# A change to a kernel

A Trainium2 kernel in Tile. Each change is traced through the code before it is run; then its result is given, and at the end why.

## The inputs

From the reference program:

~~~python
D_MODEL = 1024
BATCH = 1
SEQ = 512
DEPTH = 1
DEC_BATCH = 8
DEC_SEQ = 1
PAST_LEN = 4096
PAGE_SIZE = 128
RET_HEADS = 4
RET_DK = 128
RET_DV = 128
GDN_HEADS = 4
GDN_DK = 128
GDN_DV = 128
CONV_W = 4
D_FF = 2816
CHUNK = 64
ROPE_BASE = 10000.0
EPS = 1e-6
RET_QK = RET_HEADS * RET_DK
RET_V = RET_HEADS * RET_DV
GDN_QK = GDN_HEADS * GDN_DK
GDN_V = GDN_HEADS * GDN_DV
CONV_DIM = 2 * GDN_QK + GDN_V
SPLITS = (RET_QK, RET_QK, RET_V, RET_V, CONV_DIM, GDN_V, GDN_HEADS, GDN_HEADS, D_MODEL, D_MODEL)
D_IN = sum(SPLITS)
kernel_name = "hybrid_retention_gdn_macaron_step"
_drawn_inputs = setup_inputs
def setup_inputs(seed: int = 0) -> dict:
    key = jax.random.key(seed)
    ks = iter(jax.random.split(key, 40))
    f32 = jnp.float32
    L = DEPTH
    def nrm(shape, scale):
        return scale * jax.random.normal(next(ks), shape, f32)
    def gain(n):
        return 1.0 + nrm((L, n), 0.02)
    return {
        "x_prompt": nrm((BATCH, SEQ, D_MODEL), 1.0),
        "x_sample": nrm((DEC_BATCH, DEC_SEQ, D_MODEL), 1.0),
        "state_ret": nrm((L, DEC_BATCH, RET_HEADS, RET_DK, RET_DV), 0.1),
        "state_gdn": nrm((L, DEC_BATCH, GDN_HEADS, GDN_DK, GDN_DV), 0.1),
        "state_conv": nrm((L, DEC_BATCH, CONV_W - 1, CONV_DIM), 1.0),
        "ffn1_pre_g": gain(D_MODEL),
        "ffn1_post_g": gain(D_MODEL),
        "ffn1_w_gate": nrm((L, D_MODEL, D_FF), D_MODEL ** -0.5),
        "ffn1_w_up": nrm((L, D_MODEL, D_FF), D_MODEL ** -0.5),
        "ffn1_w_down": nrm((L, D_FF, D_MODEL), D_FF ** -0.5),
        "mix_pre_g": gain(D_MODEL),
        "mix_post_g": gain(D_MODEL),
        "w_in": nrm((L, D_MODEL, D_IN), D_MODEL ** -0.5),
        "ret_norm_g": gain(RET_V),
        "gdn_conv_w": nrm((L, CONV_W, CONV_DIM), CONV_W ** -0.5),
        "gdn_a_log": jnp.log(jax.random.uniform(next(ks), (L, GDN_HEADS), f32, 1.0, 16.0)),
        "gdn_dt_bias": nrm((L, GDN_HEADS), 0.5),
        "gdn_norm_g": gain(GDN_DV),
        "w_ret_branch": nrm((L, RET_V, D_MODEL), RET_V ** -0.5),
        "w_gdn_branch": nrm((L, GDN_V, D_MODEL), GDN_V ** -0.5),
        "w_out": nrm((L, D_MODEL, D_MODEL), D_MODEL ** -0.5),
        "ffn2_pre_g": gain(D_MODEL),
        "ffn2_post_g": gain(D_MODEL),
        "ffn2_w_gate": nrm((L, D_MODEL, D_FF), D_MODEL ** -0.5),
        "ffn2_w_up": nrm((L, D_MODEL, D_FF), D_MODEL ** -0.5),
        "ffn2_w_down": nrm((L, D_FF, D_MODEL), D_FF ** -0.5),
    }
def setup_inputs(seed=0):
    import zlib
    import numpy as np
    out = dict(_drawn_inputs(seed))
    spreads = {}
    factors = {'ffn1_post_g': 3.809,
     'mix_post_g': 10.763,
     'ret_norm_g': 19.582,
     'gdn_norm_g': 25.565,
     'ffn2_pre_g': 17.769,
     'ffn2_post_g': 34.286}
    for name, (base, spread) in spreads.items():
        noise = np.random.default_rng([zlib.crc32(name.encode()), seed]).standard_normal(out[name].shape)
        drawn = base * np.exp(spread * noise) if base else spread * noise
        out[name] = __import__('jax').numpy.asarray(drawn.astype(out[name].dtype))
    for name, factor in factors.items():
        out[name] = (out[name] * factor).astype(out[name].dtype)
    return out
~~~

## The kernel

This version passes the check below. Parts that the changes do not touch are left out, as marked.

~~~python
import numpy as np
import concourse.bass as bass
import concourse.tile as tile
from concourse import mybir
from contextlib import ExitStack
F32 = mybir.dt.float32
F32R = mybir.dt.float32r
AF = mybir.ActivationFunctionType
ALU = mybir.AluOpType
AX = mybir.AxisListType
PSUM = bass.MemoryType.PSUM
DRAM = bass.MemoryType.DRAM
P = 128
D = 1024
KD = D // P
SEQ = 512
DEC = 8
TOK = SEQ + DEC
FF = 2816
KF = FF // P
H = 4
NCH = SEQ // P
CONV_W = 4
PAST = 4096
EPS = 1e-6
DK_SCALE = 128 ** -0.5
HC = TOK // 2
HALVES = ((0, HC), (HC, HC))
PIECES, PW = 4, HC // 4
KH = KD // 2
PAD = CONV_W - 1
TURN = 48
WARM = 9
RAW_BUFS, SPLIT_BUFS, AHEAD = 2, 9, 2
SUM_LAG = 6
SLOTS = 68
PLAIN = {1: 2, 2: 3}
SPLIT_H = 10
V_G1PRE, V_G1POST, V_MPRE, V_MPOST, V_G2PRE, V_G2POST = 0, 8, 16, 24, 32, 40
V_RNORM, V_GNORM, V_CONV, V_ALOG, V_DT = 48, 52, 53, 101, 105
V_COLS = 109
RQ, RK, RV, RG, CQ, CK, CV, GZ, GR, GG, GAB = range(11)
def proj_order():
    order = [(GAB, 0)]
    for group in ((CK, CQ, CV), (RQ, RK, RV), (RG,), (GZ,)):
        order += [(kind, h) for h in range(H) for kind in group]
    for kind in (GR, GG):
        order += [(kind, m) for m in range(KD)]
    return order
# ... lines 50 to 65 left out
SEVEN = ((0, "B11", 0), (2, "T3", 1), (0, "T2", 3), (2, "T4", 4), (1, "B21", 5), (0, "T1", 6), (0, "B22", 9))
def stream(first):
    at = []
    for m in range(first, KF):
        for i, (_, _, place) in enumerate(SEVEN):
            if m == KF - 1 and i == 4:
                place = 6.5
            at.append((7 * m + place, m, i))
    return [(m, i) for _, m, i in sorted(at)]
class Kernel:
    def __init__(self, ctx, tc, a):
        self.tc, self.nc, self.a = tc, tc.nc, a
        nc = tc.nc
        pool = lambda name, **kw: ctx.enter_context(tc.tile_pool(name=name, **kw))
        self.cpool = pool("const", bufs=1)
        self.big = pool("big", bufs=SLOTS)
        self.raw = pool("raw", bufs=RAW_BUFS)
        self.whl = pool("whl", bufs=SPLIT_BUFS)
        self.wk = pool("wk", bufs=2)
        self.sm = pool("small", bufs=8)
        self.ps = pool("ps", bufs=8, space=PSUM)
        self.dram = pool("scratch", bufs=1, space=DRAM)
        self.n = 0
        self.unit_list = units()
        self.group, g, pairs = [], -1, {}
        for u in self.unit_list:
            if u[0] != "seven":
                g += 1
                self.group.append(g)
                continue
            if u[1:3] not in pairs:
                g += 1
                pairs[u[1:3]] = g
            self.group.append(pairs[u[1:3]])
        self.group.append(g + 1)
        self.first_of = {}
        for j, g in enumerate(self.group):
            self.first_of.setdefault(g, j)
        kinds = [u[0] for u in self.unit_list]
        self.on_pool = {kinds.index("win") + n for n in (3, 4)} | {kinds.index("gu2") + 3}
        self.urgent = {kinds.index("win") + 2, kinds.index("gu2") + 2}
        self.loaded = {}
        self.split_done = {}
        self.raw_next = self.split_next = self.use_next = 0
        self.slots_used = 0
        self.freed = []
        self.sums_due = []
        self.hold_sums = True
        self.rooted = False
        self.ahead = 0
        self.tasks = []
        self.share_split = False
        self.hold = False
        self.now = 0
    def spawn(self, gen):
        self.tasks.append([self.now, gen])
    def tick(self):
        self.now += 1
        self.add_sums()
        self.prefetch()
        for t in list(self.tasks):
            if t[0] <= self.now:
                try:
                    t[0] = self.now + (next(t[1]) or 1)
                except StopIteration:
                    self.tasks.remove(t)
    def finish(self):
        while self.tasks:
            self.tick()
    def name(self, s):
        self.n += 1
        return f"{s}_{self.n}"
    def slot(self, name, shape=(P, TOK), dt=F32):
        return self.big.tile(list(shape), dt, tag="b", name=self.name(name))
    def work(self, tag, n):
        bufs = {"t": 2, "s": 2, "u": 3, "v": 1, "q": 2, "c": 1}.get(tag, 1)
        return self.wk.tile([P, n], F32, tag=tag, name=self.name(tag), bufs=bufs)
    def small(self, name, shape):
        return self.sm.tile(list(shape), F32, tag="s", name=self.name(name))
    def const(self, name, shape):
        return self.cpool.tile(list(shape), F32, name=self.name(name))
    def bank(self, name):
        return self.ps.tile([P, 512], F32, tag="p", name=self.name(name))
    def dbank(self, name, n):
        return self.bank(name)[:, 0:n]
    def load_to(self, j):
        nc, a = self.nc, self.a
        while self.raw_next < min(self.group[min(j, len(self.unit_list))] + RAW_BUFS, self.group[-1]):
            u = self.unit_list[self.first_of[self.raw_next]]
            if u[0] == "seven":
                w, m = a[f"gu{u[1]}"], u[2]
                t = self.raw.tile([P, KD, P], F32, tag="raw", name=self.name("raw"))
                s1, s3, a22 = (self.slot(x, (P, KH, P)) for x in ("s1", "s3", "a22"))
                nc.sync.dma_start(out=t, in_=w[2 * m])
                nc.sync.dma_start(out=s1, in_=w[2 * m + 1, :, 0:KH])
                nc.sync.dma_start(out=s3, in_=w[2 * m, :, 0:KH])
                nc.sync.dma_start(out=a22, in_=w[2 * m + 1, :, KH:KD])
                self.sums_due.append((self.now + SUM_LAG, self.raw_next, s1, w[2 * m + 1, :, KH:KD]))
                self.sums_due.append((self.now + SUM_LAG, self.raw_next, s3, w[2 * m + 1, :, 0:KH]))
                t = [t[:, 0:KH], s3, None, a22, t[:, KH:KD], s1, None]
            else:
                kind, m, k0, k1 = u
                t = self.raw.tile([P, k1 - k0, P], F32, tag="raw", name=self.name("raw"))
                nc.sync.dma_start(out=t, in_=a[kind][m, :, k0:k1, :])
            self.loaded[self.raw_next] = t
            self.raw_next += 1
    def add_sums(self, upto=-1):
        while self.sums_due and (self.sums_due[0][0] <= self.now and not self.hold_sums or self.sums_due[0][1] <= upto):
            _, _, out, term = self.sums_due.pop(0)
            self.nc.gpsimd.dma_start(out=out, in_=term, accum_op=ALU.add)
    def cost(self, j):
        return 1 if self.unit_list[j][0] == "seven" else 2
    def prefetch(self, force=False, most=9):
        if self.hold and not force:
            return
        free = SPLIT_BUFS + sum(1 for t in self.freed if force or t + 2 <= self.now)
        last = self.split_next + most
        while self.split_next < min(last, len(self.unit_list)):
            j = self.split_next
            seven = self.cost(j) == 1
            if j >= self.use_next + (8 if seven and self.ahead else self.ahead) or self.slots_used + self.cost(j) > free:
                break
            if seven:
                self.split_seven(j)
            else:
                nk = self.unit_list[j][3] - self.unit_list[j][2]
                self.split(j, [slice(z, z + 2) for z in range(0, nk, 2)] if j in self.urgent else [slice(0, nk)])
            self.load_to(self.split_next)
    def started(self, j):
        self.split_next += 1
        self.slots_used += self.cost(j)
    def split(self, j, parts):
        if j not in self.split_done:
            self.load_to(j)
            nk = self.unit_list[j][3] - self.unit_list[j][2]
            self.split_done[j] = tuple(self.whl.tile([P, nk, P], F32R, tag="w", name=self.name("w" + t)) for t in ("hi", "lo"))
            self.started(j)
        t = self.loaded[self.group[j]]
        hi, lo = self.split_done[j]
        eng = self.nc.gpsimd if j in self.on_pool or self.share_split and j % 2 else self.nc.vector
        for ks in parts:
            self.nc.scalar.copy(hi[:, ks], t[:, ks])
            eng.tensor_tensor(lo[:, ks], t[:, ks], hi[:, ks].bitcast(F32), ALU.subtract)
    def split_seven(self, j):
        nc = self.nc
        self.load_to(j)
        i = self.unit_list[j][3]
        t = self.loaded[self.group[j]]
        if i:
            self.add_sums(self.group[j])
        s2, s4 = 2, 6
        if i == s2:
            t[s2] = self.slot("s2", (P, KH, P))
            nc.vector.scalar_tensor_tensor(out=t[s2], in0=t[5], scalar=-1.0, in1=t[0], op0=ALU.mult, op1=ALU.subtract)
        w = self.whl.tile([P, 2, KH, P], F32R, tag="w", name=self.name("w7"))
        self.split_done[j] = (w[:, 0], w[:, 1])
        self.started(j)
        nc.scalar.copy(w[:, 0], t[i])
        nc.vector.tensor_tensor(w[:, 1], t[i], w[:, 0].bitcast(F32), ALU.subtract)
        if i == 4:
            t[s4] = self.slot("s4", (P, KH, P))
            nc.vector.tensor_tensor(t[s4], t[4], t[s2], ALU.subtract)
    def next_unit(self):
        i = self.use_next
        self.use_next += 1
        self.prefetch()
        if i not in self.split_done:
            self.prefetch(True)
        return self.split_done.pop(i)
    def release(self, n=2):
        self.freed += [self.now] * n
    def passes(self, w, k, xhl, ps, first, last, more=False):
        hi, lo = w
        xh, xl = xhl
        mm = self.nc.tensor.matmul
        mm(ps, hi[:, k, :], xh, start=first, stop=False, skip_group_check=more)
        mm(ps, hi[:, k, :], xl, start=False, stop=False, skip_group_check=more)
        mm(ps, lo[:, k, :], xh, start=False, stop=last, skip_group_check=more)
    def product(self, ws, xs, name, release=1):
        ps = [self.dbank(name, n) for _, n in HALVES]
        steps = [(w, i, k) for w, ks in ws for i, k in enumerate(ks)]
        last = len(steps) - 1
        for s, (w, i, k) in enumerate(steps):
            for hf in range(2):
                while len(xs[hf]) <= k:
                    self.tick()
                self.passes(w, i, xs[hf][k], ps[hf], s == 0, s == last)
            if s == last or steps[s + 1][0] is not w:
                self.release(2 * release)
            self.tick()
        return ps
    def staged(self, jobs, size, xs, name, done, by_k):
        count = 0
        steps = [None] * len(jobs)
        for hf in range(2):
            n = HALVES[hf][1]
            ps = [None] * len(jobs)
            order = [(j, s) for j in range(len(jobs)) for s in range(size)]
            if by_k:
                order = [(j, s) for s in range(size) for j in range(len(jobs))]
            for j, s in order:
                if steps[j] is None:
                    steps[j] = [(w, i, k) for w, ks in jobs[j]() for i, k in enumerate(ks)]
                w, i, k = steps[j][s]
                while len(xs[hf]) <= k:
                    self.tick()
                if ps[j] is None:
                    ps[j] = self.dbank(name, n)
                last = s == size - 1
                self.passes(w, i, xs[hf][k], ps[j], s == 0, last)
                if hf and (last or steps[j][s + 1][0] is not w):
                    self.release()
                count += 1
                if count % 2 == 0:
                    self.tick()
                if last:
                    done(j, hf, ps[j])
    def root(self, ps, n, scale, plus=None):
        m = self.small("ms", [P, n])
        if plus is None:
            self.nc.vector.tensor_scalar(m[0:PW], ps[0:PW, 0:n], scale, EPS, ALU.mult, ALU.add)
        else:
            self.nc.vector.scalar_tensor_tensor(out=m[0:PW], in0=ps[0:PW, 0:n], scalar=scale, in1=plus, op0=ALU.mult, op1=ALU.add)
        r = self.small("rs", [P, n])
        self.nc.gpsimd.tensor_tensor(r[0:PW], m[0:PW], self.mhalf[0:PW].to_broadcast([PW, n]), ALU.pow)
        return m, r
    def sums(self, ps, acc, n):
        for c in range(n):
            self.nc.tensor.matmul(ps[0:PW, c : c + 1], acc[:, c * PW : (c + 1) * PW], self.ones[:, 0:1], start=True, stop=True)
    def spread(self, r):
        pb = self.bank("rb")
        for c in range(PIECES):
            self.nc.tensor.matmul(
                pb[:, c * PW : (c + 1) * PW], r[0:PW, c : c + 1].to_broadcast([PW, P]), self.ident[0:PW, 0:PW], start=True, stop=True
            )
        return pb[:, 0:HC]
    def rstd(self, acc, scale, wait, plus):
        ps = self.bank("ss")
        self.sums(ps, acc, PIECES)
        _, r = self.root(ps, PIECES, scale, plus)
        yield wait
        return self.spread(r)
    def split_x(self, k, hf, gcol):
        nc = self.nc
        c0, n = HALVES[hf]
        x = self.x[k][:, c0 : c0 + n]
        g = self.vec[:, gcol + k : gcol + k + 1]
        t = self.slot("xhl", (P, 2, n), F32R)
        hi, lo = t[:, 0], t[:, 1]
        nc.scalar.activation(hi, x, AF.Copy, scale=g)
        nc.vector.scalar_tensor_tensor(out=lo, in0=x, scalar=g, in1=hi.bitcast(F32), op0=ALU.mult, op1=ALU.subtract)
        return hi, lo
    def square_sum(self, acc, src, hf, first, eng):
        nc = self.nc
        n = HALVES[hf][1]
        if first:
            nc.scalar.activation(acc, src, AF.Square)
        else:
            sq = self.work("s", n)
            nc.scalar.activation(sq, src, AF.Square)
            eng.tensor_tensor(acc, acc, sq, ALU.add)
    def square(self, k, hf, eng):
        c0, n = HALVES[hf]
        x, out = self.x[k][:, c0 : c0 + n], self.sq[k][:, c0 : c0 + n]
        if eng is self.nc.scalar:
            eng.activation(out, x, AF.Square)
        else:
            eng.tensor_tensor(out, x, x, ALU.mult)
    def pre_rms(self, xs, r, plus):
        nc = self.nc
        self.sq = sq = [self.slot("sq") for _ in range(KD)]
        for hf, (c0, n) in enumerate(HALVES):
            cs = slice(c0, c0 + n)
            for k in range(KD):
                while len(xs[hf]) <= k:
                    yield 1
                self.square(k, hf, nc.scalar)
            if hf:
                self.prefetch(True, 1)
            for k in range(1, KD):
                nc.vector.tensor_tensor(sq[0][:, cs], sq[0][:, cs], sq[k][:, cs], ALU.add)
        yield 2
        yield from self.inverse_rms(sq[0], r, plus)
        self.hold = False
    def inverse_rms(self, acc, r, plus):
        nc = self.nc
        ps = self.bank("ss")
        self.sums(ps, acc, 2 * PIECES)
        m, s = self.root(ps, 2 * PIECES, 1.0 / D)
        if plus is not None:
            nc.vector.tensor_scalar(plus[0:PW], m[0:PW], EPS, None, ALU.mult)
        self.rooted = True
        yield 2
        out = self.wk.tile([P, TOK], F32, tag="rb", name=self.name("rb"), bufs=1)
        for hf, (c0, n) in enumerate(HALVES):
            pb = self.spread(s[:, hf * PIECES : (hf + 1) * PIECES])
            if hf:
                nc.vector.tensor_copy(out[:, c0 : c0 + n], pb)
            else:
                nc.scalar.copy(out[:, c0 : c0 + n], pb)
        for hf, (c0, n) in enumerate(HALVES):
            r[hf] = out[:, c0 : c0 + n]
        self.hold_sums = False
    def post(self, y, acc, hf, gnext, xs, r, plus, plus_next):
        nc = self.nc
        c0, n = HALVES[hf]
        cs = slice(c0, c0 + n)
        self.hold = self.hold_sums = gnext is not None
        yield 1
        r2 = yield from self.rstd(acc, 1.0 / D, 2 if gnext is None else 3, plus and plus[0:PW, hf * PIECES : (hf + 1) * PIECES])
        if gnext is None:
            r2s = self.work("u", n)
            nc.scalar.copy(r2s, r2)
            ts = []
            for i in range(KD + 1):
                if i < KD:
                    alone = i in (1, 4)
                    ts.append(self.slot("t", (P, n)))
                    (nc.gpsimd if alone else nc.vector).tensor_tensor(ts[i], y[i][:, cs], r2s if alone else r2, ALU.mult)
                if i:
                    k = i - 1
                    xk = self.x[k][:, cs]
                    (nc.gpsimd if k in (1, 4, 6) else nc.vector).tensor_tensor(xk, xk, ts[k], ALU.add)
                    nc.sync.dma_start(out=self.a["yT"][:, k, cs], in_=xk)
                yield 1
            return
        if not hf:
            self.rooted = False
            self.spawn(self.pre_rms(xs, r, plus_next))
        lag = 2
        for k in range(KD + lag):
            if k < KD:
                t = self.work("t", n)
                nc.vector.tensor_tensor(t, y[k][:, cs], r2, ALU.mult)
                xk = self.x[k][:, cs]
                nc.gpsimd.tensor_tensor(xk, xk, t, ALU.add)
            if k >= lag:
                xs[hf].append(self.split_x(k - lag, hf, gnext))
            yield 1
    def down(self, xin, pieces, gpost, gnext, held, plus=None, plus_next=None, x_from=None):
        nc = self.nc
        y = []
        acc = [self.work(f"acc{hf}", HC) for hf in range(2)]
        xs, r = [[], []], [None, None]
        def evac(d, hf, ps):
            if len(y) <= d:
                y.append(self.slot("y"))
            c0, n = HALVES[hf]
            self.square_sum(acc[hf], ps, hf, d == 0, nc.vector)
            nc.vector.tensor_scalar(y[d][:, c0 : c0 + n], ps, gpost[:, d : d + 1], None, ALU.mult)
            if d == KD - 1:
                self.spawn(self.post(y, acc[hf], hf, gnext, xs, r, plus, plus_next))
        def job():
            ws, k = [], 0
            for cnt in pieces:
                ws.append((self.next_unit(), range(k, k + cnt)))
                k += cnt
            return ws
        for d in range(KD - held):
            if d == 2 and x_from is not None:
                self.x = [self.slot("x") for _ in range(KD)]
                for k in range(KD):
                    nc.sync.dma_start(out=self.x[k], in_=x_from[:, k, :])
            ps = self.product(job(), xin, "dn")
            for hf in range(2):
                evac(d, hf, ps[hf])
        self.staged([job] * held, sum(pieces), xin, "dn", lambda j, hf, ps: evac(KD - held + j, hf, ps), False)
        return xs, r
    def two_first(self, xs, name, by_k):
        banks = [[None, None], [None, None]]
        early = self.slot("early")
        def done(j, hf, ps):
            if j == 0:
                c0, n = HALVES[hf]
                self.nc.scalar.copy(early[:, c0 : c0 + n], ps)
                ps = early[:, c0 : c0 + n]
            banks[j][hf] = ps
        self.staged([lambda: [(self.next_unit(), range(KD))]] * 2, KD, xs, name, done, by_k)
        return banks
    def token_factors(self, xs, gcol, F):
        nc = self.nc
        while len(xs[1]) < KD or not self.rooted:
            yield 1
        tt, stt = nc.vector.tensor_tensor, nc.vector.scalar_tensor_tensor
        for k in range(KH):
            x1, x2 = self.x[k], self.x[k + KH]
            x11, x12, x21, x22 = x1[:, 0:HC], x1[:, HC:TOK], x2[:, 0:HC], x2[:, HC:TOK]
            g1, g2 = (self.vec[:, gcol + z : gcol + z + 1] for z in (k, k + KH))
            ta, tb = self.slot("ta", (P, 2, HC)), self.slot("tb", (P, 2, HC))
            d = self.slot("xd", (P, 2, HC))
            nc.scalar.activation(d[:, 0], x22, AF.Copy, scale=g2)
            tt(d[:, 1], x11, x12, ALU.subtract)
            stt(out=ta[:, 1], in0=x12, scalar=g1, in1=d[:, 0], op0=ALU.mult, op1=ALU.subtract)
            nc.scalar.activation(ta[:, 0], d[:, 1], AF.Copy, scale=g1)
            stt(out=tb[:, 0], in0=x11, scalar=g1, in1=ta[:, 1], op0=ALU.mult, op1=ALU.subtract)
            stt(out=tb[:, 1], in0=x21, scalar=g2, in1=tb[:, 0], op0=ALU.mult, op1=ALU.subtract)
            yield 1
            for t, names in ((ta, ("T1", "T3")), (tb, ("T2", "T4"))):
                hi, lo = self.slot("th", (P, 2, HC), F32R), self.slot("tl", (P, 2, HC), F32R)
                nc.scalar.copy(hi, t)
                tt(lo, t, hi.bitcast(F32), ALU.subtract)
                for z in range(2):
                    F[names[z]].append((hi[:, z], lo[:, z]))
            F["B11"].append(xs[0][k])
            F["B21"].append(xs[0][k + KH])
            F["B22"].append(xs[1][k + KH])
            yield 2
    def seven(self, F, name, banks, i):
        b, tokens, _ = SEVEN[i]
        w = self.next_unit()
# ... lines 476 to 485 left out
    def ffn(self, plain, xs, r, gpre, gpost, gnext, plus, plus_next, x_from):
# ... lines 487 to 490 left out
        F = {x: [] for x in ("B11", "B21", "B22", "T1", "T2", "T3", "T4")}
        def split_h(h):
            hh = self.slot("hh", (P, TOK), F32R)
            hl = self.slot("hl", (P, TOK), F32R)
            nc.scalar.copy(hh, h)
            yield 1
            tt(hl, h, hh.bitcast(F32), ALU.subtract)
            for hf, (c0, n) in enumerate(HALVES):
                hx[hf].append((hh[:, c0 : c0 + n], hl[:, c0 : c0 + n]))
        def hidden(pg, pu):
            h = self.slot("h")
            while r[0] is None or r[1] is None:
                yield 1
            ts = [self.work("t", HC) for _ in range(2)]
            for hf in range(2):
                tt(ts[hf], pg[hf], r[hf], ALU.mult)
            yield 1
            ss = [self.work("s", HC) for _ in range(2)]
            for hf in range(2):
                nc.scalar.activation(ss[hf], ts[hf], AF.Silu)
            yield 1
            for hf, (c0, n) in enumerate(HALVES):
                tt(h[:, c0 : c0 + n], pu[hf], ss[hf], ALU.mult)
            yield 2
            yield from split_h(h)
        def pair(m):
# ... lines 517 to 545 left out
            def first(t):
                yield 1
                s = self.work("s", HC)
                nc.scalar.activation(s, t, AF.Silu)
                yield 1
                tt(h[:, 0:HC], v["c21"], s, ALU.mult)
            def second(t):
                yield 1
                s = self.work("s", HC)
                nc.scalar.activation(s, t, AF.Silu)
                yield 1
                tt(h[:, HC:TOK], v["c22"], s, ALU.mult)
                if m < SPLIT_H:
                    yield 1
                    yield from split_h(h)
                else:
                    hs.append(h)
            return banks, at
        self.spawn(self.token_factors(xs, gpre, F))
        self.spawn(hidden(*self.two_first(xs, "g", True)))
        for m in range(1, plain):
            pg = self.product([(self.next_unit(), range(KD))], xs, "g")
            pu = self.product([(self.next_unit(), range(KD))], xs, "u")
            self.spawn(hidden(pg, pu))
        while r[0] is None or r[1] is None:
            self.tick()
        pairs = {}
        for m, i in stream(plain):
            if m not in pairs:
                pairs[m] = pair(m)
            banks, at = pairs[m]
            self.seven(F, "sv", banks, i)
            at(i)
        def late():
            while len(hx[1]) < SPLIT_H or len(hs) < KF - SPLIT_H:
                yield 1
            for h in hs:
                yield from split_h(h)
                yield 1
        self.spawn(late())
        return self.down(hx, (8, 7, 7), gpost, gnext, 1, plus, plus_next, x_from)
    def run(self):
        nc, a = self.nc, self.a
        c = self.cpool
        warm = c.tile([P, 1], F32, name="warm")
        nc.gpsimd.memset(warm, 0.0)
        nc.scalar.activation(warm, warm, AF.Silu)
        self.vec = c.tile([P, V_COLS], F32, name="vec")
        nc.sync.dma_start(out=self.vec, in_=a["vec"])
        self.x = [self.slot("x") for _ in range(KD)]
        self.ones = c.tile([P, P], F32, name="ones")
        nc.gpsimd.memset(self.ones, 1.0)
        self.mhalf = c.tile([P, 1], F32, name="mhalf")
        nc.gpsimd.memset(self.mhalf, -0.5)
        ps = self.bank("warm")
# ... lines 601 to 605 left out
        self.cst = c.tile([P, 3, P], F32, name="cst")
        nc.sync.dma_start(out=self.cst, in_=a["cst"])
        self.ident, self.triu, self.negm = (self.cst[:, i, :] for i in range(3))
        self.gh = c.tile([P, 16], F32, name="gh")
# ... lines 610 to 612 left out
        xs, r = [[], []], [None, None]
# ... lines 614 to 618 left out
        self.split(2, [slice(0, KD)])
        self.sq = [self.slot("sq") for _ in range(KD)]
        for hf, (sq_eng, add_eng) in enumerate(((nc.gpsimd, nc.gpsimd), (nc.scalar, nc.vector))):
            c0, n = HALVES[hf]
            acc = self.sq[0][:, c0 : c0 + n]
            for k in range(KD):
                self.square(k, hf, sq_eng)
                if k:
                    add_eng.tensor_tensor(acc, acc, self.sq[k][:, c0 : c0 + n], ALU.add)
        self.ahead = AHEAD
        def begin():
            yield 12
            yield from self.inverse_rms(self.sq[0], r, plus1)
        self.spawn(begin())
        xs, r = self.ffn(PLAIN[1], xs, r, V_G1PRE, self.gh[:, 0:8], V_MPRE, plus1, None, a["xT"])
        xs, r = self.mixer(xs, r, plus2)
        x2 = self.dram.tile([P, KD, TOK], F32, name="x2")
        def keep():
            while len(xs[1]) < KD or r[1] is None:
                yield 1
            for k in range(KD):
                nc.sync.dma_start(out=x2[:, k, :], in_=self.x[k])
                yield 1
# ... lines 642 to 644 left out
    def load_first(self):
        nc, a = self.nc, self.a
        t = self.raw.tile([P, KD, P], F32, tag="raw", name=self.name("raw"))
        self.loaded[0] = t
        self.raw_next = 1
        for k in range(0, KD, 2):
            ks = slice(k, k + 2)
            nc.sync.dma_start(out=t[:, ks], in_=a["gu1"][0, :, ks, :])
            for z in (k, k + 1):
                nc.sync.dma_start(out=self.x[z][:, 0:HC], in_=a["xT"][:, z, 0:HC])
        self.load_to(0)
    def evac_r(self, out, ps, r, off=0):
        for hf, (c0, n) in enumerate(HALVES):
            self.nc.vector.tensor_tensor(out[:, off + c0 : off + c0 + n], ps[hf], r[hf], ALU.mult)
    def mixer(self, xs, r, plus_next):
# ... lines 660 to 662 left out
        self.kcol = c.tile([P, H], F32, name="kcol")
        nc.sync.dma_start(out=self.kcol, in_=a["ret_col"])
        def positions():
            self.cos = sl("cos", (P, TOK))
            self.sin = sl("sin", (P, TOK))
            nc.sync.dma_start(out=self.cos, in_=a["rope"][:, 0, :])
            nc.sync.dma_start(out=self.sin, in_=a["rope"][:, 1, :])
            self.dT = sl("dT", (P, H, P))
            nc.sync.dma_start(out=self.dT, in_=a["ret_d"])
            self.grow = sl("grow", (P, H, P))
            nc.sync.dma_start(out=self.grow, in_=a["ret_row"])
            yield 8
            for hf, (c0, n) in enumerate(HALVES):
                for t in (self.cos, self.sin):
                    nc.gpsimd.tensor_tensor(t[:, c0 : c0 + n], t[:, c0 : c0 + n], r[hf], ALU.mult)
# ... lines 678 to 681 left out
        self.cprm = c.tile([P, 12, PAD], F32, name="cprm")
        self.rdec = c.tile([P, 3, H, DEC], F32, name="rdec")
        self.go, self.ro = [None] * H, [None] * H
        self.ohl, self.oparts, self.sgd = {}, {}, {}
        self.on_dec_r = c.tile([P, H, DEC], F32, name="on_dec_r")
        self.on_dec_g = c.tile([P, H, DEC], F32, name="on_dec_g")
        self.turn = 0
        self.gcol = None
        self.dec_done = set()
        tiles, gate, lead = {}, {}, {}
        def project(kind, h):
            if kind == GAB:
                lead[GAB, 0], lead[CK, 0] = self.two_first(xs, "p", True)
                return
            if (kind, h) == (CK, 0):
                return
            ps = self.product([(self.next_unit(), range(KD))], xs, "p")
            if lead:
                lead[kind, h] = ps
                if len(lead) < 4:
                    return
                while r[0] is None or r[1] is None:
                    self.tick()
                self.spawn(self.gates(self.gate_rows(lead[GAB, 0])))
                for kind in (CK, CQ):
                    tiles[kind] = self.conv(lead[kind, 0], kind, 0)
                lead.clear()
                self.share_split = True
                kind = CV
            if (kind, h) == (CK, 1):
                self.spawn(positions())
            if kind in (CQ, CK, CV):
                tiles[kind] = self.conv(ps, kind, h)
                if kind == CV:
                    self.spawn(self.gdn_head(h, tiles[CQ], tiles[CK], tiles[CV]))
                    if h == H - 1:
                        self.spawn(self.decode_gdn())
            elif kind in (RQ, RK):
                tiles[kind] = self.rope(ps, kind, h)
            elif kind == RV:
                v = sl("rv", (P, TOK))
                self.evac_r(v, ps, r)
                nc.gpsimd.tensor_copy(self.rdec[:, 2, h, :], v[:, SEQ:TOK])
                self.spawn(self.ret_head(h, tiles[RQ], tiles[RK], v))
                if h == H - 1:
                    self.spawn(self.decode_ret())
            elif kind in (RG, GZ):
                s = sl("sg", (P, TOK))
                self.evac_r(s, ps, r)
                self.spawn(self.finish_head(kind, h, s))
            else:
                t = sl("gate", (P, TOK))
                self.evac_r(t, ps, r)
                gate[kind, h] = t
                def tanh():
                    yield 2
                    nc.scalar.activation(t, t, AF.Tanh, scale=0.5)
                self.spawn(tanh())
        for kind, h in proj_order()[: -2 * KD]:
            project(kind, h)
        yx, part = [[], []], []
        for out, g in ((RG, GR), (GZ, GG)):
            for m in range(0, KD, 2):
                project(g, m)
                project(g, m + 1)
                if m == 0:
                    while any((out, h) not in self.oparts for h in range(H)) or out not in self.dec_done:
                        self.tick()
                    self.finish_decode(out)
                    ox = [[self.ohl[out, h, hf] for h in range(H)] for hf in range(2)]
# ... lines 752 to 756 left out
        self.share_split = False
        return self.down(yx, (8,), self.vec[:, V_MPOST : V_MPOST + 8], V_G2PRE, 3, None, plus_next)
    def branch(self, g, m, gate, ps, part, yx):
        nc = self.nc
        yield 1
# ... lines 762 to 772 left out
        for hf, (c0, n) in enumerate(HALVES):
# ... lines 774 to 778 left out
        for hf, (c0, n) in enumerate(HALVES):
# ... lines 780 to 786 left out
    def tr(self, out, in_):
        p = in_.shape[0]
        self.nc.tensor.transpose(out, in_, self.ident[0:p, 0:p])
    def gate_rows(self, ps):
        rows = self.slot("rows", (P, TOK))
        for hf, (c0, n) in enumerate(HALVES):
            self.nc.vector.tensor_tensor(rows[0:8, c0 : c0 + n], ps[hf][0:8], self.r[hf][0:8], ALU.mult)
        return rows
    def gates(self, rows):
# ... lines 796 to 801 left out
        ga = c.tile([P, 5, H], F32, name="ga")
        gb = c.tile([P, 5, H], F32, name="gb")
# ... lines 804 to 826 left out
        g = c.tile([P, 5, H], F32, name="gg")
# ... lines 828 to 831 left out
        beta = c.tile([P, 5, H], F32, name="beta")
# ... lines 833 to 846 left out
        self.gcol = c.tile([P, NCH, H], F32, name="gcol")
        nc.vector.tensor_copy(self.gcol, pc[:, 0:16])
        self.dgb = c.tile([P, 2, H, DEC], F32, name="dgb")
        nc.scalar.activation(self.dgb[:, 0], pc[:, 16:48], AF.Exp)
        nc.vector.tensor_copy(self.dgb[:, 1], pc[:, 48:80])
        self.neg_eg = c.tile([P, NCH, H], F32, name="neg_eg")
        nc.scalar.activation(self.neg_eg, self.gcol, AF.Exp)
        nc.vector.tensor_scalar(self.neg_eg, self.neg_eg, -1.0, None, ALU.mult)
        self.ekd = c.tile([P, NCH, H], F32, name="ekd")
    def decays(self, h):
# ... lines 857 to 878 left out
        return eg, dt
    def conv(self, ps, kind, h):
        nc = self.nc
        i = {CQ: 0, CK: 4, CV: 8}[kind] + h
        cin = self.slot("cin", (P, PAD + SEQ))
        nc.vector.memset(cin[:, 0:PAD], 0.0)
        for hf, (c0, n) in enumerate(HALVES):
            n = min(n, SEQ - c0)
            nc.vector.tensor_tensor(cin[:, PAD + c0 : PAD + c0 + n], ps[hf][:, 0:n], self.r[hf][:, 0:n], ALU.mult)
        new = slice(SEQ - HC, HC)
        nc.vector.tensor_tensor(self.cdec[:, i, PAD, :], ps[1][:, new], self.r[1][:, new], ALU.mult)
        nc.gpsimd.tensor_copy(self.cprm[:, i, :], cin[:, SEQ : SEQ + PAD])
        acc = self.slot("cv", (P, SEQ))
        w = self.vec[:, V_CONV + 4 * i : V_CONV + 4 * i + 4]
        nc.scalar.activation(acc, cin[:, 0:SEQ], AF.Copy, scale=w[:, 0:1])
        for j in range(1, CONV_W):
            nc.vector.scalar_tensor_tensor(
                out=acc, in0=cin[:, j : j + SEQ], scalar=w[:, j : j + 1], in1=acc, op0=ALU.mult, op1=ALU.add
            )
        self.spawn(self.silu_later(acc))
        return acc
    def silu_later(self, t):
        yield 5
        self.nc.scalar.activation(t, t, AF.Silu)
    def rope(self, ps, kind, h):
        nc = self.nc
        out = self.slot("rp", (P, TOK))
        for hf, (c0, n) in enumerate(HALVES):
            t = self.work("u", n)
            o = out[:, c0 : c0 + n]
            nc.vector.tensor_tensor(o, ps[hf], self.cos[:, c0 : c0 + n], ALU.mult)
            nc.vector.tensor_tensor(t[0:64], ps[hf][64:128], self.sin[0:64, c0 : c0 + n], ALU.mult)
            nc.vector.tensor_tensor(t[64:128], ps[hf][0:64], self.sin[64:128, c0 : c0 + n], ALU.mult)
            nc.vector.tensor_tensor(o, o, t, ALU.add)
        nc.gpsimd.tensor_copy(self.rdec[:, 0 if kind == RQ else 1, h, :], out[:, SEQ:TOK])
        return out
    def bc(self, col):
        return col.unsqueeze(2).to_broadcast([P, NCH, P])
    def transposed(self, src):
        pt = self.bank("tr")
        for i in range(NCH):
            self.tr(pt[:, i * P : (i + 1) * P], src[:, i * P : (i + 1) * P])
        return pt
# ... lines 922 to 973 left out
    def gdn_head(self, h, q, k, v):
# ... lines 975 to 990 left out
        cols = self.const("cols", [P, 6, NCH])
# ... lines 992 to 1008 left out
        AT = sl("AT", (P, NCH, P))
# ... lines 1010 to 1033 left out
        TT = out[0]
# ... lines 1035 to 1041 left out
        U = AT
        S = sl("S", (P, NCH, P))
# ... lines 1044 to 1084 left out
    def inverse(self, AT, out, eng):
        nc, a = self.nc, self.a
        sl = self.slot
        NB = P // 32
        s1 = self.dram.tile([NB, NCH, 32, 32], F32, tag="s1", name=self.name("s1"), bufs=2)
# ... lines 1090 to 1093 left out
        L = [sl("L", (P, 16, 32)) for _ in range(2)]
# ... lines 1095 to 1112 left out
        s2 = self.dram.tile([NB, NCH, 32, 32], F32, tag="s2", name=self.name("s2"), bufs=2)
# ... lines 1114 to 1117 left out
        TT = sl("TT", (P, NCH, P))
# ... lines 1119 to 1162 left out
    def finish_head(self, kind, h, sg):
# ... lines 1164 to 1166 left out
        sgd = self.cpool.tile([P, DEC], F32, name=self.name("sgd"))
# ... lines 1168 to 1183 left out
        for hf, (c0, n) in enumerate(HALVES):
            self.ohl[kind, h, hf] = (hi[:, c0 : c0 + n], lo[:, c0 : c0 + n])
    def column_sums(self, src, n):
        ps = self.bank("cs")
        self.nc.tensor.matmul(ps[:, 0:n], self.ones, src, start=True, stop=True)
        return ps[:, 0:n]
    def rsqrt(self, src, n, scale, name, out):
        nc = self.nc
        ps = self.bank("cs")
# ... lines 1193 to 1202 left out
    def broadcast_rows(self, cols, name):
        nc = self.nc
        pt = self.bank("tr32")
        self.tr(pt[0:32, 0:P], cols)
        rows = self.slot(name, (32, P))
        nc.vector.tensor_copy(rows, pt[0:32, 0:P])
        d = self.dram.tile([32 * P], F32, name=self.name(name))
        nc.sync.dma_start(out=d.rearrange("(r e) -> r e", e=P), in_=rows)
        return d
    def state_update(self, rows, k, src, decay, out):
        nc = self.nc
        for i in range(8):
# ... lines 1215 to 1217 left out
                out=rb.rearrange("p b e -> p (b e)"), in_=rows[i * 512 : (i + 1) * 512].unsqueeze(0).to_broadcast([P, 512])
            )
            s = self.load_state(src, i)
            yield 13
            decay(s, h, b0)
            yield 4
            for b in range(4):
# ... lines 1225 to 1228 left out
    def load_state(self, src, i):
        h, b0 = i // 2, 4 * (i % 2)
        s = self.slot("sd", (P, 4, P))
        self.nc.sync.dma_start(out=s, in_=src[:, h, b0 : b0 + 4, :])
        return s
    def state_products(self, src, rhs, n):
        nc = self.nc
        acc = self.cpool.tile([P, 32 * n], F32, name=self.name("sp"))
# ... lines 1237 to 1246 left out
    def decode_ret(self):
        nc, c = self.nc, self.cpool
        q, k, v = (self.rdec[:, i] for i in range(3))
        ks = c.tile([P, H, DEC], F32, name="rks")
# ... lines 1251 to 1255 left out
        t = c.tile([P, H, DEC], F32, name="rdo")
# ... lines 1257 to 1264 left out
        sq = self.small("rsq", [P, 32])
# ... lines 1266 to 1273 left out
        def decay(s, h, b0):
            nc.scalar.mul(s, s, 1.0 - 2.0 ** (-5.0 - h))
        yield from self.state_update(rows, ks, self.a["sret"], decay, self.a["srets"])
    def decode_gdn(self):
# ... lines 1278 to 1292 left out
        sq = self.small("gsq", [P, 64])
# ... lines 1294 to 1297 left out
        kq = c.tile([P, H, DEC, 2], F32, name="gkq")
        rs4 = rs.rearrange("p (t h b) -> p t h b", t=2, b=DEC)
        kn = c.tile([P, H, DEC], F32, name="gkn")
# ... lines 1301 to 1309 left out
        u = c.tile([P, H, DEC], F32, name="gu")
# ... lines 1311 to 1313 left out
        o = c.tile([P, H, DEC], F32, name="gdo")
# ... lines 1315 to 1318 left out
        sq = self.small("gosq", [P, H, DEC])
# ... lines 1320 to 1327 left out
        def decay(s, h, b0):
            for b in range(4):
                nc.scalar.activation(s[:, b, :], s[:, b, :], AF.Copy, scale=eg[:, h, b0 + b : b0 + b + 1])
        yield from self.state_update(rows, kn, self.a["sgdn"], decay, self.a["sgdns"])
    def finish_decode(self, kind):
        nc = self.nc
        on = self.on_dec_r if kind == RG else self.on_dec_g
        for h in range(H):
            hi, lo, g = self.oparts[kind, h]
            f = self.small("df", [P, DEC])
            nc.vector.scalar_tensor_tensor(out=f, in0=on[:, h, :], scalar=g, in1=self.sgd[kind, h], op0=ALU.mult, op1=ALU.mult)
            nc.scalar.copy(hi[:, SEQ:TOK], f)
            nc.vector.tensor_tensor(lo[:, SEQ:TOK], f, hi[:, SEQ:TOK].bitcast(F32), ALU.subtract)
# ... lines 1341 to 1346 left out
    def col_tiles(w):
        return w.reshape(w.shape[0] // P, P, w.shape[1] // P, P).transpose(2, 1, 0, 3)
# ... lines 1349 to 1355 left out
    for kind, h in proj_order():
# ... lines 1357 to 1366 left out
    cols = lambda v: v.reshape(-1, P).T
# ... lines 1368 to 1396 left out
OUTS = {
# ... lines 1398 to 1405 left out
def kernel(**inputs):
# ... lines 1407 to 1411 left out
    for k, v in arrays.items():
        a[k] = nc.dram_tensor(f"{k}_in", v.shape, mybir.dt.from_np(v.dtype), kind="ExternalInput").ap()
    for k, s in OUTS.items():
        a[k] = nc.dram_tensor(f"{k}_out", s, F32, kind="ExternalOutput").ap()
# ... lines 1416 to 1432 left out
~~~

## The check

Each version is built for the chip and then run in the instruction-level simulator with its race detector on. The run must end, and the outputs must be finite and agree with the reference within bounds. A version can fail by a data race, a semaphore race, a deadlock, NaN or inf, wrong values, a read of memory that it has not written, or a refusal by the build. The simulator fills memory that was never written with NaN and refuses most reads of bytes that still belong to an earlier tile. Tile gives a tile its slot at its first write; tiles of one tag take their slots in the order in which the code first writes them, while other ready work may be reordered; a deadlock over slots is found when the kernel is built. The race detector takes semaphore waits and drains, with what follows from them, as order. Queue order serves between TensorE's matmuls and transposes, except in the row-tile case below; on another engine it does not order a compute instruction's write after an earlier compute instruction's read, whatever the distance. It also counts as data races, when nothing orders them, two engines on one PSUM bank and 32-partition quadrant, reads included; two matmuls from different row tiles of one tiling mode into one bank and quadrant; and two Pool instructions in which different Q7 cores both read or both write the same 16 partitions, the cores being counted from each operand's start partition. A wait on an engine's compute instruction covers its earlier compute instructions. Most reads of SBUF or PSUM bytes last written under another tensor's name are refused, padding included.

## Change 1, to the kernel above

~~~diff
--- before.py
+++ after.py
@@ -34,7 +34,7 @@
 RAW_BUFS, SPLIT_BUFS, AHEAD = 2, 9, 2
 SUM_LAG = 6
 SLOTS = 68
-PLAIN = {1: 2, 2: 3}
+PLAIN = {1: 3, 2: 4}
 SPLIT_H = 10
 V_G1PRE, V_G1POST, V_MPRE, V_MPOST, V_G2PRE, V_G2POST = 0, 8, 16, 24, 32, 40
 V_RNORM, V_GNORM, V_CONV, V_ALOG, V_DT = 48, 52, 53, 101, 105
@@ -101,9 +101,6 @@
         self.first_of = {}
         for j, g in enumerate(self.group):
             self.first_of.setdefault(g, j)
-        kinds = [u[0] for u in self.unit_list]
-        self.on_pool = {kinds.index("win") + n for n in (3, 4)} | {kinds.index("gu2") + 3}
-        self.urgent = {kinds.index("win") + 2, kinds.index("gu2") + 2}
         self.loaded = {}
         self.split_done = {}
         self.raw_next = self.split_next = self.use_next = 0
@@ -116,6 +113,7 @@
         self.tasks = []
         self.share_split = False
         self.hold = False
+        self.leads = 0
         self.now = 0
     def spawn(self, gen):
         self.tasks.append([self.now, gen])
@@ -183,13 +181,15 @@
         while self.split_next < min(last, len(self.unit_list)):
             j = self.split_next
             seven = self.cost(j) == 1
+            if seven and self.hold_sums and not force:
+                break
             if j >= self.use_next + (8 if seven and self.ahead else self.ahead) or self.slots_used + self.cost(j) > free:
                 break
             if seven:
                 self.split_seven(j)
             else:
                 nk = self.unit_list[j][3] - self.unit_list[j][2]
-                self.split(j, [slice(z, z + 2) for z in range(0, nk, 2)] if j in self.urgent else [slice(0, nk)])
+                self.split(j, [slice(0, nk)])
             self.load_to(self.split_next)
     def started(self, j):
         self.split_next += 1
@@ -202,7 +202,7 @@
             self.started(j)
         t = self.loaded[self.group[j]]
         hi, lo = self.split_done[j]
-        eng = self.nc.gpsimd if j in self.on_pool or self.share_split and j % 2 else self.nc.vector
+        eng = self.nc.gpsimd if self.share_split and j % 2 else self.nc.vector
         for ks in parts:
             self.nc.scalar.copy(hi[:, ks], t[:, ks])
             eng.tensor_tensor(lo[:, ks], t[:, ks], hi[:, ks].bitcast(F32), ALU.subtract)
@@ -229,8 +229,8 @@
         i = self.use_next
         self.use_next += 1
         self.prefetch()
-        if i not in self.split_done:
-            self.prefetch(True)
+        while i not in self.split_done:
+            self.prefetch(True, 1)
         return self.split_done.pop(i)
     def release(self, n=2):
         self.freed += [self.now] * n
@@ -334,19 +334,17 @@
     def pre_rms(self, xs, r, plus):
         nc = self.nc
         self.sq = sq = [self.slot("sq") for _ in range(KD)]
-        for hf, (c0, n) in enumerate(HALVES):
-            cs = slice(c0, c0 + n)
+        for hf in range(2):
             for k in range(KD):
                 while len(xs[hf]) <= k:
                     yield 1
                 self.square(k, hf, nc.scalar)
-            if hf:
-                self.prefetch(True, 1)
-            for k in range(1, KD):
-                nc.vector.tensor_tensor(sq[0][:, cs], sq[0][:, cs], sq[k][:, cs], ALU.add)
-        yield 2
+        for k in range(1, KD):
+            nc.vector.tensor_tensor(sq[0], sq[0], sq[k], ALU.add)
+        while not self.leads:
+            yield 1
+        yield 1
         yield from self.inverse_rms(sq[0], r, plus)
-        self.hold = False
     def inverse_rms(self, acc, r, plus):
         nc = self.nc
         ps = self.bank("ss")
@@ -355,7 +353,8 @@
         if plus is not None:
             nc.vector.tensor_scalar(plus[0:PW], m[0:PW], EPS, None, ALU.mult)
         self.rooted = True
-        yield 2
+        self.hold = False
+        yield 4
         out = self.wk.tile([P, TOK], F32, tag="rb", name=self.name("rb"), bufs=1)
         for hf, (c0, n) in enumerate(HALVES):
             pb = self.spread(s[:, hf * PIECES : (hf + 1) * PIECES])
@@ -371,7 +370,7 @@
         c0, n = HALVES[hf]
         cs = slice(c0, c0 + n)
         self.hold = self.hold_sums = gnext is not None
-        yield 1
+        yield 1 if gnext is None else 2
         r2 = yield from self.rstd(acc, 1.0 / D, 2 if gnext is None else 3, plus and plus[0:PW, hf * PIECES : (hf + 1) * PIECES])
         if gnext is None:
             r2s = self.work("u", n)
@@ -391,6 +390,7 @@
             return
         if not hf:
             self.rooted = False
+            self.leads = 0
             self.spawn(self.pre_rms(xs, r, plus_next))
         lag = 2
         for k in range(KD + lag):
@@ -401,7 +401,11 @@
                 nc.gpsimd.tensor_tensor(xk, xk, t, ALU.add)
             if k >= lag:
                 xs[hf].append(self.split_x(k - lag, hf, gnext))
+            if not hf and k == 1:
+                self.prefetch(True, 1)
             yield 1
+        if not hf:
+            self.prefetch(True, 2)
     def down(self, xin, pieces, gpost, gnext, held, plus=None, plus_next=None, x_from=None):
         nc = self.nc
         y = []
@@ -431,16 +435,33 @@
                 evac(d, hf, ps[hf])
         self.staged([job] * held, sum(pieces), xin, "dn", lambda j, hf, ps: evac(KD - held + j, hf, ps), False)
         return xs, r
-    def two_first(self, xs, name, by_k):
-        banks = [[None, None], [None, None]]
-        early = self.slot("early")
-        def done(j, hf, ps):
-            if j == 0:
-                c0, n = HALVES[hf]
-                self.nc.scalar.copy(early[:, c0 : c0 + n], ps)
-                ps = early[:, c0 : c0 + n]
-            banks[j][hf] = ps
-        self.staged([lambda: [(self.next_unit(), range(KD))]] * 2, KD, xs, name, done, by_k)
+    def first_units(self, xs, name, groups):
+        n = sum(len(g) for g in groups)
+        ws, banks = [None] * n, [[None, None] for _ in range(n)]
+        early = [self.slot("early") for _ in range(n // 2)]
+        for hf, (c0, cols) in enumerate(HALVES):
+            for group in groups:
+                ps = {}
+                for k in range(KD):
+                    for j in group:
+                        if ws[j] is None:
+                            ws[j] = self.next_unit()
+                        while len(xs[hf]) <= k:
+                            self.tick()
+                        if j not in ps:
+                            ps[j] = self.dbank(name, cols)
+                        self.passes(ws[j], k, xs[hf][k], ps[j], k == 0, k == KD - 1)
+                    if len(group) > 1 or k % 2:
+                        self.tick()
+                for j in group:
+                    banks[j][hf] = ps[j]
+                    if hf:
+                        self.release()
+                    else:
+                        banks[j][0] = early[j // 2][:, j % 2 * HC : j % 2 * HC + cols]
+                        self.nc.scalar.copy(banks[j][0], ps[j])
+                if hf:
+                    self.leads += 1
         return banks
     def token_factors(self, xs, gcol, F):
         nc = self.nc
@@ -562,8 +583,12 @@
                     hs.append(h)
             return banks, at
         self.spawn(self.token_factors(xs, gpre, F))
-        self.spawn(hidden(*self.two_first(xs, "g", True)))
-        for m in range(1, plain):
+        lead = self.first_units(xs, "g", ((0,), (1,)) if x_from is self.a["xT"] else ((0, 1), (2, 3)))
+        def leads():
+            for j in range(0, len(lead), 2):
+                yield from hidden(*lead[j : j + 2])
+        self.spawn(leads())
+        for m in range(len(lead) // 2, plain):
             pg = self.product([(self.next_unit(), range(KD))], xs, "g")
             pu = self.product([(self.next_unit(), range(KD))], xs, "u")
             self.spawn(hidden(pg, pu))
@@ -627,7 +652,7 @@
                     add_eng.tensor_tensor(acc, acc, self.sq[k][:, c0 : c0 + n], ALU.add)
         self.ahead = AHEAD
         def begin():
-            yield 12
+            yield 14
             yield from self.inverse_rms(self.sq[0], r, plus1)
         self.spawn(begin())
         xs, r = self.ffn(PLAIN[1], xs, r, V_G1PRE, self.gh[:, 0:8], V_MPRE, plus1, None, a["xT"])
@@ -688,29 +713,17 @@
         self.turn = 0
         self.gcol = None
         self.dec_done = set()
-        tiles, gate, lead = {}, {}, {}
+        tiles, gate, lead = {}, {}, []
         def project(kind, h):
-            if kind == GAB:
-                lead[GAB, 0], lead[CK, 0] = self.two_first(xs, "p", True)
-                return
-            if (kind, h) == (CK, 0):
-                return
-            ps = self.product([(self.next_unit(), range(KD))], xs, "p")
             if lead:
-                lead[kind, h] = ps
-                if len(lead) < 4:
-                    return
-                while r[0] is None or r[1] is None:
-                    self.tick()
-                self.spawn(self.gates(self.gate_rows(lead[GAB, 0])))
-                for kind in (CK, CQ):
-                    tiles[kind] = self.conv(lead[kind, 0], kind, 0)
-                lead.clear()
-                self.share_split = True
-                kind = CV
+                ps = lead.pop(0)
+            else:
+                ps = self.product([(self.next_unit(), range(KD))], xs, "p")
             if (kind, h) == (CK, 1):
                 self.spawn(positions())
-            if kind in (CQ, CK, CV):
+            if kind == GAB:
+                self.spawn(self.gates(self.gate_rows(ps)))
+            elif kind in (CQ, CK, CV):
                 tiles[kind] = self.conv(ps, kind, h)
                 if kind == CV:
                     self.spawn(self.gdn_head(h, tiles[CQ], tiles[CK], tiles[CV]))
@@ -737,6 +750,10 @@
                     yield 2
                     nc.scalar.activation(t, t, AF.Tanh, scale=0.5)
                 self.spawn(tanh())
+        lead += self.first_units(xs, "p", ((0, 1), (2, 3)))
+        while r[0] is None or r[1] is None:
+            self.tick()
+        self.share_split = True
         for kind, h in proj_order()[: -2 * KD]:
             project(kind, h)
         yx, part = [[], []], []
@@ -1218,7 +1235,7 @@
                 out=rb.rearrange("p b e -> p (b e)"), in_=rows[i * 512 : (i + 1) * 512].unsqueeze(0).to_broadcast([P, 512])
             )
             s = self.load_state(src, i)
-            yield 13
+            yield 14
             decay(s, h, b0)
             yield 4
             for b in range(4):
~~~

### Trace

1. Hunks in order.
- `PLAIN` {1: 3, 2: 4}: more plain units, fewer seven products.
- `on_pool`, `urgent` go; `leads` is added.
- `prefetch`: sevens stop while `hold_sums` is set, unless forced; `split` always gets one slice.
- `next_unit`: a `while` with `prefetch(True, 1)`.
- `pre_rms`: squares for both halves, then full-width adds, then a wait on `leads`.
- `inverse_rms`: `hold` clears at the root, `yield 4`.
- `post`: `yield 2`, `leads = 0`, two forced prefetches.
- `two_first` becomes `first_units`: PSUM tag "p", big tag "b" (`early`), whl tag "w".
- `ffn`, `begin`, `project` follow; `state_update` yields 14.

2. Can `while i not in split_done` spin for ever in Python? `prefetch` breaks on `j >= use_next + ahead` or on `slots_used + cost > free`. `use_next` is already i+1, and splits go in unit order, so j ≤ i and the first break cannot fire. For the second, take four leads at once. When `down` returns, each weight has been released: by `release(2 * release)` in `product` or by `release()` in `staged` on `hf`. Only pre-split next units are outstanding. Units 0 to 3 cost 2 each: 2, 4, 6, 8, against `SPLIT_BUFS` 9. A fifth would need 10 and is refused, which never blocks units 0 to 3. At hf 1 group (0,1) releases 4 and group (2,3) another 4. The FFN down job takes 6. The loop ends.

3. Can the forced prefetches in `post` over-subscribe "w"? With a held FFN job 6 are in use; `prefetch(True, 1)` takes 8. The call with 2 then meets 10 > 9 and breaks if nothing is freed, or proceeds after a code-ordered release. In the mixer, held=3 one-unit jobs are also 6. Each tile counted free has its last matmul written earlier in the code, so slot waits point backwards. All held jobs were fetched in half 0, so the next units are the following phase's plain ones.

4. PSUM, 8 banks. In `first_units`, half 0 takes two banks per group and `self.nc.scalar.copy(banks[j][0], ps[j])` ends each. Half 1 leaves four live: units 0 to 3. Beside them: post's `rb` banks (at most two, and gone once `xs[1]` is full), one `ss`, and spreads read at once by copies. During group (2,3) of half 1: 4 leads + 1 `ss` + 1 spread = 6. Then FFN 2 writes `pg` for m=2: 4+2 = 6. `leads()` reads the first gate bank at its first tick, its up bank two ticks later, and the second pair about five ticks after the start. `pu` for m=2 comes after eight ticks, when these four are consumed. In the mixer all four are popped by `project` before any `product`. The count stays within 8.

5. Does r arrive before the readers, and can the `leads` wait hang? `post` for half 0 sets `leads = 0` and then spawns `pre_rms`, about six ticks after half 0 ends; staged half 1 lasts 11 or 12 ticks and the first units also need `xs[0]`, appended after that. So no stale 2 is seen. `first_units` does not read r; after group (0,1) of half 1, `leads` is 1, `pre_rms` goes on, and r is set about six ticks later. `hidden` loops until r is set and the mixer has `while r[0] is None or r[1] is None: self.tick()`. FFN 1 uses `begin`, which ignores `leads`. No cycle.

6. `pre_rms`: `tt(sq[0], sq[0], sq[k])` spans 520 columns. `HALVES` = (0,260), (260,260), and both halves of all eight were squared by the preceding loops. All bytes are written under those names. The in-place add is exact overlap, on Vector, with both inputs starting at partition 0.

7. `early`: n=4 gives two tiles; columns `j % 2 * HC` give 0:260 and 260:520. Unit 1 writes 260:520 of tile 0, unit 3 of tile 1; with n=2, one tile. Reads: `hidden` and `conv` read exactly `ps[0][:, 0:260]`; `gate_rows` reads partitions 0:8 of it. All 128 partitions are written by ACT. ACT reading PSUM and writing SBUF fp32 is legal. `conv` half 1 reads 252 columns plus `new` = 252:260 from the bank's 260, all written by the matmuls.

8. Order of `hx`. It is filled by completion, so the m order matters. FFN 2: `leads` runs m=0 then m=1 in one generator, each about five ticks, about ten total; m=2 is spawned only after sixteen product ticks. FFN 1: r around tick 19, m=0 done near 24, m=1 spawned after 32. Plain m (≤3) all lie below `SPLIT_H` 10, so ten split and twelve go to `hs`; the `late()` condition is met.

9. Work tags. "t" has 2: `hidden` holds two for a tick. Could `post` take a third? It ends its "t" use before the last `xs[1]` append, which r depends on. The two lead hiddens run in sequence. Closed.

10. Big slots, 68. At the FFN 1 end, hx 44 + y 8 + x 8 = 60, then xhl and sq grow by about two a tick; each half-1 step in `staged` ends two hx tiles, four a tick. The later `yield 2` shifts growth later, so pressure falls. In FFN 2's start: x 8, xhl 16, T 16, early 2, hh/hl 8, seven loads 6: 56 plus transients of three. The seven end is unchanged: `SPLIT_H` still gives 20 + 12. The mixer's inner totals lie in left-out lines; `early` is two tiles there and dies at the four pops.

11. `hold_sums` and sevens: could a needed seven be blocked? Sevens start after `while r[0] is None`; r is set just before `hold_sums = False` in the same run of the task. `next_unit` forces anyway, and `split_seven` calls `add_sums(self.group[j])` for i > 0. Accumulating DMAs are ordered after the loads by Tile, and consumers after them.

12. Raw pool of 2: `load_to` writes group g+1 after those of group g-1's splits that read its `raw` tile are written. `PLAIN` shifts where sevens begin only; `units` and `layouts` are left out.

13. Engines: split subtraction moves from Pool to Vector for three units; both operands are SBUF at partition 0. Pool splits under `share_split` start at partition 0 as well, so no new core offset arises. Matmul groups interleave in separate banks with `start` at k=0 and `stop` at k=7; the Trainium skill's PSUM page makes `first_mm` clear only its own bank and quadrants, so neither sum is lost.

14. `project`: `lead` holds GAB, CK0, CQ0, CV0, matching `proj_order()`'s first four. `lead +=` is at mixer scope; `project` only pops. `positions` is still spawned at (CK,1). `x_from is self.a["xT"]` compares the same dictionary object for FFN 1; FFN 2's call is left out. `yield 14` adds eight ticks per decode task and no live tile.

15. Weighing: no fault follows from the printed lines. The riskiest new access is the four lead banks held across the root and the next product; the reads in `hidden` and the pops in `project` close it. Residual risk is slot pressure in unseen mixer lines. Forecast: it passes.

Verdict before the run: it passes the check (chance of passing: 81 in 100).

### Result

The version passed the check.

## Why change 1 passed

A near version deadlocked:

~~~text
DeadlockException: Deadlock detected!
Tile s_1908_11775 (needed by I-11777, InstActivation from kernel.py::531) is waiting for a slot of tag 's' of pool 'wk' (bufs=2); all of that tag's slots are held by s_1906_11771, s_1907_11772.
Tile raw_1923_11853 (needed by I-11857, InstDMACopy from kernel.py::157) is waiting for a slot of tag 'raw' of pool 'raw' (bufs=2); all of that tag's slots are held by raw_1870_11643, raw_1902_11762.
If the tiles on a line above must be live at the same time, raise bufs= for their tag or give some of them another tag.
  line 1431, in kernel: with tile.TileContext(nc) as tc, ExitStack() as ctx:
~~~

From that version to this one:

~~~diff
--- before.py
+++ after.py
@@ -585,6 +585,8 @@
         self.spawn(self.token_factors(xs, gpre, F))
         lead = self.first_units(xs, "g", ((0,), (1,)) if x_from is self.a["xT"] else ((0, 1), (2, 3)))
-        for j in range(0, len(lead), 2):
-            self.spawn(hidden(*lead[j : j + 2]))
+        def leads():
+            for j in range(0, len(lead), 2):
+                yield from hidden(*lead[j : j + 2])
+        self.spawn(leads())
         for m in range(len(lead) // 2, plain):
             pg = self.product([(self.next_unit(), range(KD))], xs, "g")
~~~

The place that could most easily have broken is the pair of hidden blocks that the four leads of FFN 2 produce. Each `hidden` takes two tiles of `wk` tag "s", which has two slots (`"s": 2`). They are written by its Silu activations and last read one tick later by `tt(h[:, c0 : c0 + n], pu[hf], ss[hf], ALU.mult)`.

The near version spawned both generators together. Both were ready in the same ticks, so the second one's two Silus were written into the code before the first one's multiplies, which free the slots. The message fits: `s_1908_11775` waits for an activation while `s_1906_11771` and `s_1907_11772` hold both slots. That these two are the first block's pair is likely from the numbering.

The message does not name what kept those multiplies back. A likely link is the last step of `token_factors`, which the next tick writes ahead of the multiplies: its ACT activations stand behind the blocked Silu, and its Vector operations that read them stand ahead of the multiplies. No weight split falls in that tick, since `prefetch` stops at `use_next + self.ahead`; the waiting `raw` load, numbered later, follows a later split.

Here `yield from hidden(*lead[j : j + 2])` in one task writes the first block's multiplies before the second block's Silus. The kernel before the change spawned one lead block, the next following sixteen product ticks later. The slot rule comes from the code and the message.

On a chip. No chip run of this version is shown, and a pass in the simulator leaves that open.

The trace in hindsight. The forecast was right. 

Step 9 decided it, with "The two lead hiddens run in sequence". It counts `work` tag "t" but not `work` tag "s", the tag in the near run's message; its other "s" is the `small` pool. It shows no cycle, and step 15 ranks the PSUM lead banks as riskiest.

The recount in step 4 holds narrowly: the second pair's multiply falls in the eighth tick of the `pg` product, before `pu` is written.

Step 10 on the mixer and step 12 on `units` rest on left-out lines. The pass settles their slot doubts for this build, and the doubts in steps 2 and 5 about a loop or wait that never ends.

To carry over. When a change makes several generator tasks ready in the same tick, write out their interleaved first writes and last reads for every small pool tag, and check that each freeing read is written before the next task claims the slot.
